# A change to a kernel

A Trainium2 kernel in raw Bass. Each change is traced through the code before it is run; then its result is given, and at the end why.

## The inputs

From the reference program:

~~~python
D_MODEL = 1024
BATCH = 1
SEQ = 256
DEPTH = 2
HEAD_DIM = 64
N_BRANCH = 4
BRANCH_WIDTH = D_MODEL // N_BRANCH
N_META = 16
BLOCK = 128
N_FRONT_PAD = BLOCK - N_META
SB_HEADS = BRANCH_WIDTH // HEAD_DIM
GLA_HEADS = BRANCH_WIDTH // HEAD_DIM
GLA_DK = HEAD_DIM // 2
GLA_DV = HEAD_DIM
GLA_LOW_RANK = 16
GLA_GATE_NORMALIZER = 16.0
ML_HEADS = BRANCH_WIDTH // HEAD_DIM
ML_DH = HEAD_DIM
CONV_WIDTH = 4
RET_HEADS = BRANCH_WIDTH // HEAD_DIM
RET_DH = HEAD_DIM
D_FF = -(-8 * D_MODEL // (3 * 256)) * 256
ROPE_BASE = 10000.0
NORM_EPS = 1e-6
IN_SPLIT_SIZES = (
    BRANCH_WIDTH, BRANCH_WIDTH, BRANCH_WIDTH,
    GLA_HEADS * GLA_DK, GLA_HEADS * GLA_DK, GLA_HEADS * GLA_DV,
    GLA_HEADS * GLA_DV, GLA_LOW_RANK,
    2 * BRANCH_WIDTH, BRANCH_WIDTH, ML_HEADS, ML_HEADS, BRANCH_WIDTH,
    BRANCH_WIDTH, BRANCH_WIDTH, BRANCH_WIDTH, BRANCH_WIDTH,
    N_BRANCH * D_MODEL,
)
IN_WIDTH = sum(IN_SPLIT_SIZES)
kernel_name = "hybrid_sb_gla_mlstm_retnet_block"
def setup_inputs(seed: int = 0) -> dict:
    key = jax.random.key(seed)
    ks = jax.random.split(key, 24)
    def nrm(k, shape, scale):
        return jax.random.normal(k, shape, F32) * scale
    def gain(k, shape):
        return 1.0 + 0.02 * jax.random.normal(k, shape, F32)
    return {
        'x': nrm(ks[0], (BATCH, SEQ, D_MODEL), 1.0),
        'meta_tokens': nrm(ks[1], (N_META, D_MODEL), 1.0),
        'norm_mix_pre': gain(ks[2], (DEPTH, D_MODEL)),
        'norm_mix_post': gain(ks[3], (DEPTH, D_MODEL)),
        'norm_ffn_pre': gain(ks[4], (DEPTH, D_MODEL)),
        'norm_ffn_post': gain(ks[5], (DEPTH, D_MODEL)),
        'w_in': nrm(ks[6], (DEPTH, D_MODEL, IN_WIDTH), D_MODEL ** -0.5),
        'gla_w_gate_up': nrm(ks[7], (DEPTH, GLA_LOW_RANK, GLA_HEADS * GLA_DK), GLA_LOW_RANK ** -0.5),
        'gla_b_gate': nrm(ks[8], (DEPTH, GLA_HEADS * GLA_DK), 0.1),
        'gla_norm': gain(ks[9], (DEPTH, GLA_HEADS * GLA_DV)),
        'ml_conv': nrm(ks[10], (DEPTH, CONV_WIDTH, 2 * BRANCH_WIDTH), CONV_WIDTH ** -0.5),
        'ml_b_i': nrm(ks[11], (DEPTH, ML_HEADS), 0.1),
        'ml_b_f': jnp.linspace(3.0, 6.0, ML_HEADS, dtype=F32)[None, :] + nrm(ks[12], (DEPTH, ML_HEADS), 0.1),
        'ml_norm': gain(ks[13], (DEPTH, BRANCH_WIDTH)),
        'ret_norm': gain(ks[14], (DEPTH, BRANCH_WIDTH)),
        'w_branch': nrm(ks[15], (DEPTH, N_BRANCH, BRANCH_WIDTH, D_MODEL), BRANCH_WIDTH ** -0.5),
        'b_merge': nrm(ks[16], (DEPTH, N_BRANCH, D_MODEL), 0.1),
        'w_out': nrm(ks[17], (DEPTH, D_MODEL, D_MODEL), D_MODEL ** -0.5),
        'ffn_w_gate': nrm(ks[18], (DEPTH, D_MODEL, D_FF), D_MODEL ** -0.5),
        'ffn_w_up': nrm(ks[19], (DEPTH, D_MODEL, D_FF), D_MODEL ** -0.5),
        'ffn_w_down': nrm(ks[20], (DEPTH, D_FF, D_MODEL), D_FF ** -0.5),
    }
def setup_inputs(seed=0):
    import zlib
    import numpy as np
    out = dict(_drawn_inputs(seed))
    spreads = {}
    factors = {'norm_ffn_post': 2.962,
     'gla_norm': 16.744,
     'ml_b_i': 64.0,
     'ml_norm': 18.404,
     'ret_norm': 18.164}
    for name, (base, spread) in spreads.items():
        noise = np.random.default_rng([zlib.crc32(name.encode()), seed]).standard_normal(out[name].shape)
        drawn = base * np.exp(spread * noise) if base else spread * noise
        out[name] = __import__('jax').numpy.asarray(drawn.astype(out[name].dtype))
    for name, factor in factors.items():
        out[name] = (out[name] * factor).astype(out[name].dtype)
    return out
~~~

## The kernel

This version passes the check below. Parts that the changes do not touch are left out, as marked.

~~~python
import itertools
from contextlib import ExitStack
import numpy as np
import concourse.bass as bass
from concourse import mybir
F32 = mybir.dt.float32
F32R = mybir.dt.float32r
ALU = mybir.AluOpType
ACT = mybir.ActivationFunctionType
ds = bass.ds
P = 128
D = 1024
KT = D // P
DEPTH = 2
META = 16
SEQ = 256
T = META + SEQ
HEADS = 4
HD = 64
DFF = 2816
FT = DFF // P
EPS = 1e-6
GLA_NORMALIZER = 16.0
NEG = -1e30
KB1, KB2 = META, META + P
SCW = 3 * P
# ... lines 27 to 30 left out
R_MIXPRE, R_MIXPOST, R_FFNPRE, R_FFNPOST, R_BGATE, R_GLAN, R_MLN, R_RETN, R_CONV, R_BMERGE = (
    0, 8, 16, 24, 32, 33, 35, 37, 39, 55)
NPAR = 87
# ... lines 34 to 38 left out
MIX_NO = {name: n for n, (name, _, _) in enumerate(MIX)}
TILES_OF = {"small": 1, "two": 2}
TURNS = ("mv", "gv", "rv", "sbv")
# ... lines 42 to 60 stand in the diff
    c["ident"][:] = np.eye(P)
    c["mean"][:] = 1.0 / D
    c["negtri"][:] = -(p[:, None] >= p[None, :]).astype(float)
    c["negones"][:] = -1
    c["eps"][:] = EPS
    r, head = p % 32, p // 32
# ... lines 67 to 70 left out
    q0 = np.arange(T)[None, :]
# ... lines 72 to 77 left out
    for h in range(HEADS):
        c["decay"][:, h * SCW:(h + 1) * SCW] = np.where(le, np.exp(log_gamma[h] * (q - p[:, None])), 0) / 8
    c["decay0"][:] = np.where(le0, np.exp(log_gamma[head][:, None] * (q0 - r[:, None])), 0) / 8
    half = HD // 2
    freq = (10000.0 ** (-np.arange(half, dtype=np.float32) / half)).astype(np.float32)
# ... lines 83 to 98 stand in the diff
           ("group", "gr"), ("load_tables", 1), ("conv", 0), ("group", "rg"), ("load_tables", 2), ("conv", 1), ("group", "gqk"),
           ("conv", 2), ("group", "rq"), ("conv", 3), ("group", "rk"), ("conv_silu",),
           ("group", "mv"), ("rot", 0), ("rot", 1),
# ... lines 102 to 135 left out
BEHIND = {
# ... lines 137 to 148 left out
    13: [("values", 2, 1), ("ret_scores0",), ("ret_scores", 0)],
    14: [("ret_scores", 1)],
# ... lines 151 to 162 stand in the diff
    29: [("branch", 3)],
    30: [("branch", 4)],
# ... lines 165 to 168 left out
def logit_place(j):
    pair, n = divmod(j // 2, 4)
# ... lines 171 to 175 left out
ROUND_AHEAD = 4
REST_AHEAD = 3
WARM_START, WARM_FIRST, WARM_NORM, WARM_PRE = 8, 4, 4, 3
RING, NORM_BANK = (0, 1, 2, 3), 5
# ... lines 180 to 184 left out
def plan_tiles():
    first, signal, place = [], [], []
# ... lines 187 to 205 left out
        turn = itertools.cycle(RING[:2])
# ... lines 207 to 238 left out
def build(nc, x, meta_tokens, norm_mix_pre, norm_mix_post, norm_ffn_pre, norm_ffn_post, w_in, gla_w_gate_up,
          gla_b_gate, gla_norm, ml_conv, ml_b_i, ml_b_f, ml_norm, ret_norm, w_branch, b_merge, w_out,
          ffn_w_gate, ffn_w_up, ffn_w_down, consts, out):
    TILE, SIGNAL, PLACE, TILE_OUT = plan_tiles()
    with ExitStack() as ctx:
        def sb(name, shape, dt=F32):
            return ctx.enter_context(nc.sbuf_tensor(name, shape, dt))
        def sem(name):
            return ctx.enter_context(nc.semaphore(name))
# ... lines 248 to 253 left out
        xh = sb("xh", [P, KT, T], F32R)
        xl = sb("xl", [P, KT, T], F32R)
        const = sb("const", [P, CONST_W])
        par = sb("par", [P, DEPTH, NPAR])
# ... lines 258 to 264 stand in the diff
        cut = {}
        at = 0
        for n, w in CONSTS:
            cut[n] = const[:, at:at + w]
            at += w
        def c3(name, n):
            return cut[name].rearrange("p (a b) -> p a b", a=n)
        def region(name, words):
            return ctx.enter_context(nc.sbuf_tensor(name, [P, words], F32))
# ... lines 274 to 299 left out
        M = dict(zip([n for n, _ in mix_spec], made))
        conv_at = b0 + sum(room(s) for _, s in mix_spec[:4])
        made, end = tenants(conv_at, [(n, s, F32) for n, s in gla_spec])
        M.update(zip([n for n, _ in gla_spec], made))
        assert end <= conv_at + 4 * 4 * (T + 3)
        (yh,), e1 = tenants(b0, [("yh", [P, 8, T], F32R)])
        (yl,), _ = tenants(e1, [("yl", [P, 8, T], F32R)])
# ... lines 307 to 314 left out
        (osq,), _ = tenants(b0, [("osq", [P, 6, T], F32)])
        (prows,), _ = tenants(b0, [("prows", [NPAR, DEPTH, P], F32)])
        (otok,), _ = tenants(b0, [("otok", [P, 2, D], F32)])
        banks = ctx.enter_context(nc.psum_tensor("banks", [P, 8, 512], F32))
        sc = [banks[:, 2 + i, :] for i in range(2)]
        ex, k0, e0, ops = (banks[:, 4 + i, :] for i in range(4))
        z_banks = [*sc, ex, e0]
        def meta_values(mix, pair):
# ... lines 323 to 332 stand in the diff
        branch_loaded = [sem(f"branch_loaded{i}") for i in range(2)]
        hi_ready, lo_ready = sem("hi_ready"), sem("lo_ready")
        half_used, tile_done = sem("half_used"), sem("tile_done")
        bank_free = [sem(f"bank_free{i}") for i in range(8)]
        first_loaded, const_loaded, par_loaded, par_late, meta_loaded, misc_set, bias_loaded = (
            sem(n) for n in ("first_loaded", "const_loaded", "par_loaded", "par_late", "meta_loaded", "misc_set", "bias_loaded"))
        x_loaded = [sem(f"x_loaded{i}") for i in range(2)]
        sq_ready = [[sem(f"sq_ready{n}_l{i}") for n in range(4)] for i in range(DEPTH)]
        out_rows, out_stored = sem("out_rows"), sem("out_stored")
        pair_done = sem("pair_done")
# ... lines 343 to 357 stand in the diff
         sb_keep, sb_p, ml_w, o_ready, o_free, den_dve, osq_ready,
         y_step, yh_ready, yl_ready, gates_ready, branch_free,
         half_ready, merge_step, mh_ready, ml_ready, ah_ready, al_ready, turn_ready, turn_free) = (per_layer(n) for n in names)
        G_MIX = [l * GROUPS for l in range(DEPTH)]
        G_LOGIT = [g + len(MIX) for g in G_MIX]
# ... lines 363 to 378 left out
        def bank_of(t):
            return banks[:, PLACE[t][0], :]
# ... lines 381 to 386 left out
        def wait_taken(eng, t, i=0, step=0):
            free, n, per = uses_of(t, step)
            eng.wait_ge(free, n + 1 + i * per)
        def group_tile(l, name):
            return TILE[l][("group", name)]
# ... lines 392 to 394 left out
                    parts[name](l, *which)
        def wait_h(eng, l, n, k):
# ... lines 397 to 402 stand in the diff
        PARAM_ROWS = [(r, src.rearrange("l (a p) -> a l p", p=P)) for r, src in (
            (R_MIXPRE, norm_mix_pre), (R_MIXPOST, norm_mix_post), (R_FFNPRE, norm_ffn_pre), (R_FFNPOST, norm_ffn_post),
# ... lines 405 to 412 left out
        def _(sp):
            def load(g, src, i=0, step=0, nk=KT):
                if g >= 2:
                    sp.wait_ge(hi_ready, 2 * (g - 1) + i * (2 * step))
                    sp.wait_ge(lo_ready, 2 * (g - 1) + i * (2 * step))
# ... lines 418 to 423 stand in the diff
                             x[0].rearrange("(b p) n -> p b n", p=P)[:, :, n * 512:n * 512 + 512]).then_inc(x_loaded[n], 16)
            load_rows(sp, PARAM_ROWS[4:7], par_loaded)
            for l in range(DEPTH):
                g = G_MIX[l]
                for name, c, kind in MIX:
                    if kind == "small":
                        load(g, cols(w_in[l], C_CODE, 32))
                        sp.dma_start(raw[g % 2][:, :, 32:64], cols(w_in[l], C_MI, 32)).then_inc(small_loaded, 16)
# ... lines 432 to 437 stand in the diff
                wo = w_out[l].rearrange("(k p) m -> p k m", p=P)
                wg = ffn_w_gate[l].rearrange("(k p) m -> p k m", p=P)
# ... lines 440 to 461 left out
            for n in range(4):
                half, b = n // 2, n % 2
# ... lines 464 to 468 left out
        def _(pe):
# ... lines 470 to 488 left out
            def features(t, g, c, mh, ml, q0, i=0, step=0):
                wh, wl = use_half(g, c, i, step)
                ps = open_tile(t, i, 2 * step)
                f = half_cols(g, c)
                for k in range(KT):
                    last = product(ps[:, 0:T - q0], wh[:, k, f], wl[:, k, f], mh[:, k, q0:], ml[:, k, q0:],
                                   k == 0, k == KT - 1)
                close_tile(last, t)
# ... lines 497 to 516 left out
            def mean_square(l, n, q0):
                t = TILE[l][f"norm{n}"]
                ps = open_tile(t)
                def tile(k):
                    pe.wait_ge(sq_ready[l][n], k + 1)
                    last = mm(ps[:, 0:T - q0], cut["mean"], sq[:, k, q0:], start=k == 0, stop=k == KT - 1)
# ... lines 523 to 533 left out
            def mean_square_first():
                t = TILE[0]["norm0"]
                ps = open_tile(t)
                pe.wait_ge(ss_ready, 10)
                mm(ps[:, 0:META], cut["mean"][0:META, :], sq[0:META, 0, 0:META], start=True, stop=True)
                for b, at in enumerate((KB1, KB2)):
                    for n in range(2):
                        last = mm(ps[:, at:at + P], cut["mean"], sq[:, 1 + 2 * b + n, 0:P], start=n == 0, stop=n == 1)
                close_tile(last, t)
            def first(l):
                g, t = G_MIX[l], group_tile(l, "small")
                assert MIX_NO["small"] == 0 and MIX_NO["mqk0"] == 1 and group_tile(l, "mqk0") == t + 1
                together([(t, g, 0), (t + 1, g + 1, 0), (t + 2, g + 1, 1)], in_step(FIRST_LAGS[l]), xh, xl, 0,
                         lambda k: pe.wait_ge(xh_ready[l], k + 1), lambda k: pe.wait_ge(xl_ready[l], k + 1))
# ... lines 548 to 554 stand in the diff
                    wait_taken(pe, group_tile(l, name) + j)
                if 0 < n < 3:
                    pe.wait_ge(turn_free[l], 2 * n)
                if n == 3:
                    pe.wait_ge(e0_free[l], 1)
                    wait_taken(pe, group_tile(l, "mqk0") + 1)
                ps, ps0 = turn_banks(name)
                for b, tok in enumerate((KB1, KB2)):
                    for j in range(2):
                        at = 256 * b + P * j
                        last = nc.tensor.transpose(ps[:, at:at + P], M["osb"][:, 2 * mix + j, tok:tok + P], cut["ident"])
                last.then_inc(turn_ready[l], 1)
                for j in range(2):
                    last = nc.tensor.transpose(ps0[0:META, P * j:P * j + P], M["osb"][:, 2 * mix + j, 0:META], cut["ident"])
                last.then_inc(turn_ready[l], 1)
            def gate(l):
                t = TILE[l][("gate",)]
# ... lines 572 to 586 stand in the diff
            def open_scores(l, mix, h):
                j = 4 * mix + h
# ... lines 589 to 595 left out
            def scores0(l, mix, qs, ks):
                d = open_scores0(l, mix)
                for h in range(HEADS):
                    i, rows = h // 2, head_rows[h]
                    last = mm(d[quad[h], 0:T], ks[rows, i, 0:32], qs[rows, i, :], start=True, stop=True)
                last.then_inc(k0_ready[l], 1)
            def scores(l, mix, i, qs, ks):
                dst = [open_scores(l, mix, 2 * i + h) for h in range(2)]
                for h in range(2):
                    mm(dst[h][:, 0:256], ks[head_rows[h], i, KB1:KB2], qs[head_rows[h], i, KB1:], start=True, stop=True)
                for h in range(2):
# ... lines 607 to 613 stand in the diff
                for h in (2 * i, 2 * i + 1):
# ... lines 615 to 620 stand in the diff
                    mm(k0[quad[h], 0:T], cut["negtri0"][quad[h], :], M["pt0"][quad[h], :], start=False, stop=False, skip_group_check=True)
                for h in heads:
                    mm(k0[quad[h], KB1:T], cut["negones"][:, 0:32], keep[:, h, 0:256], start=False, stop=False, skip_group_check=True)
# ... lines 624 to 631 left out
            def gla_scores0(l):
# ... lines 633 to 635 left out
                for h in range(HEADS):
                    mm(d[quad[h], 0:META], M["k00"][quad[h], :], M["q0"][quad[h], :], start=True, stop=True)
                    last = mm(d[quad[h], META:T], M["kr0"][quad[h], 0:32], M["qa"][quad[h], :], start=True, stop=True)
                last.then_inc(k0_ready[l], 1)
            def gla_scores(l, i):
                pe.wait_ge(ex_free[l], HEADS)
                dst = [open_scores(l, GLA, 2 * i + h) for h in range(2)]
                rows = [quad[2 * i + h] for h in range(2)]
# ... lines 644 to 649 left out
            def ml_exponent0(l):
                pe.wait_ge(ml_dve[l], 10)
                pe.wait_ge(e0_free[l], 1)
                for h in range(HEADS):
                    last = mm(e0[quad[h], 0:T], gl[:, 0:32], gr_rows[:, h, :], start=True, stop=True)
                last.then_inc(e0_ready[l], 1)
            def ml_exponent(l, h):
                pe.wait_ge(ex_free[l], HEADS + h)
                mm(ex[:, 0:256], gl[:, KB1:KB2], gr_rows[:, h, KB1:], start=True, stop=True)
                mm(ex[:, 256:SCW], gl[:, KB2:], gr_rows[:, h, KB2:], start=True, stop=True).then_inc(ex_ready[l], 1)
            def wait_p(l, mix, h):
                if mix == SB:
                    pe.wait_ge(sb_p0, l + 1)
                    pe.wait_ge(sb_p[l], h + 1)
                else:
                    pe.wait_ge(k0_free[l], mix + 1)
# ... lines 666 to 678 stand in the diff
                if n:
                    pe.wait_ge(o_free[l], n)
# ... lines 681 to 688 left out
                for h in heads:
                    last = mm(ops[head_rows[h], KB2:T], M["v"][:, 1, mix, h * HD:h * HD + HD], M["pt"][:, h, 256:SCW], start=False, stop=True)
# ... lines 691 to 701 left out
            def ret_scores0(l):
                pe.wait_ge(rot_done[l], 4)
                scores0(l, RET, M["rq"], M["rk"])
# ... lines 705 to 720 stand in the diff
                    pe.wait_ge(spread_free[l], 6)
                    pe.wait_ge(yh_ready[l], 8)
                    pe.wait_ge(yl_ready[l], 8)
                wh, wl = use_half(G_LOGIT[l] + at // 2, at % 2)
                c = at % 2 * P
                for pair in range(2):
# ... lines 727 to 729 left out
                    for n in (2 * pair, 2 * pair + 1):
                        for k in range(2):
                            last = product(branch_banks[j % 3][:, n % 2, 0:T - q0], wh[:, 2 * n + k, c:c + P], wl[:, 2 * n + k, c:c + P],
# ... lines 733 to 739 stand in the diff
                "ml_scores": lambda l, i: scores(l, ML, i, mq, mk), "ml_den": ml_den,
                "ret_scores0": ret_scores0, "ret_scores": lambda l, i: scores(l, RET, i, M["rq"], M["rk"]),
# ... lines 742 to 760 left out
            def down(l):
                q0, g, t = q_start(l), G_DOWN[l], TILE[l]["down"]
                with pe.Fori(0, 2) as i:
                    for j in range(6):
                        n = DOWN_K[j % 3]
                        for c in range(2):
                            wh, wl = use_half(g + j, c, i, 6)
                            tt = t + 2 * (j // 3) + c
# ... lines 769 to 788 left out
                nc.tensor.transpose(ps[:, 0:META], xt[0:META, 0, f], cut["ident"][0:META, 0:META])
                nc.tensor.transpose(ps[:, KB1:KB2], xt[:, 1, f], cut["ident"])
                close_tile(nc.tensor.transpose(ps[:, KB2:T], xt[:, 2, f], cut["ident"]), k)
# ... lines 792 to 795 left out
                close_tile(nc.tensor.transpose(open_tile(t)[:, 0:NPAR], prows[:, l, :], cut["ident"][0:NPAR, 0:NPAR]), t)
# ... lines 797 to 817 left out
                    last = nc.tensor.transpose(ps[:, c * P:c * P + P], hT[:, 4 * half + c, META + b * P:META + b * P + P], cut["ident"])
                close_tile(last, TILE_OUT + n)
        @block.scalar
        def _(act):
# ... lines 822 to 843 left out
            def taken(ins, t):
                ins.then_inc(bank_free[PLACE[t][0]], 1)
# ... lines 846 to 879 left out
            def first(l):
                t, half = group_tile(l, "small"), 2 * G_MIX[l] + ROUND_AHEAD
                wait_tile(act, t)
                taken(fn(M["small"][:], bank_of(t)[:, 0:T], ACT.Identity, bias=ifbias[:, l:l + 1]), t)
                round_half(half + 1)
                for j in range(2):
                    wait_tile(act, t + 1 + j)
# ... lines 887 to 909 stand in the diff
                    elif j:
                        round_half(half)
                        round_half(half + 1)
            def logit(l, j):
# ... lines 914 to 916 left out
                at = n * KT + m
                taken(fn(gates[:, at, q0:], bank_of(t)[:, 0:T - q0], ACT.Sigmoid if j >= SIGMOID_FROM else ACT.Identity,
                         bias=par[:, l, R_BMERGE + at:R_BMERGE + at + 1]), t)
                round_half(2 * G_LOGIT[l] + logit_half(j) + ROUND_AHEAD)
# ... lines 921 to 927 stand in the diff
                    wait_taken(act, TILE[l][("logit", j)])
                v = v[:, n, 0:4, q0:] if n < 4 else v[:, 0:2, 4:6, q0:]
                fn(v, v, ACT.Sigmoid).then_inc(gates_ready[l], 1)
            def gate(l):
# ... lines 932 to 951 left out
            def gla_exp_(l):
# ... lines 953 to 955 left out
                for dst, src, scale, bias in ((M["qa"], cum[:, KB1:], s, ref[:, 0:1]), (M["qb"], cum[:, KB2:], s, ref[:, 1:2]),
                                              (M["q0"], cum[:, 0:META], s, 0.0), (M["kr0"], cum[:, 0:KB2], -s, ref[:, 2:3]),
# ... lines 958 to 965 stand in the diff
            def sb_soft0(l):
                act.wait_ge(k0_ready[l], 1)
# ... lines 968 to 979 left out
            def ml_w0(l):
                act.wait_ge(e0_free[l], 2)
                fn(M["gwork2"][:], M["gwork"][:], ACT.Exp).then_inc(ml_w[l], 1)
            def ml_w_(l, h):
                act.wait_ge(ex_free[l], HEADS + h + 1)
                if h >= 2:
                    act.wait_ge(sc_free[l], 4 * ML + h - 1)
# ... lines 987 to 1006 stand in the diff
                    round_y(l, n)
            def y_rest(l, p):
                act.wait_ge(y_step[l], p + 1)
# ... lines 1010 to 1113 left out
        def _(dve):
# ... lines 1115 to 1125 left out
            def taken(ins, t):
                ins.then_inc(bank_free[PLACE[t][0]], 1)
# ... lines 1128 to 1177 left out
            def first(l):
# ... lines 1179 to 1183 left out
            def group(l, name):
# ... lines 1185 to 1187 left out
            def turn(l, name):
                mix, n = V_OF[name], TURNS.index(name)
                ps, ps0 = turn_banks(name)
                dve.wait_ge(pad_set[l], 5)
                dve.wait_ge(turn_ready[l], 2 * n + 1)
                nc.vector.tensor_copy(M["v"][:, :, mix, :], ps.rearrange("p (b c) -> p b c", b=2)).then_inc(turn_free[l], 1)
                dve.wait_ge(turn_ready[l], 2 * n + 2)
                for h in range(HEADS):
                    ins = nc.vector.tensor_copy(meta_values(mix, h // 2)[quad_real[h], h % 2 * HD:h % 2 * HD + HD], ps0[0:META, h * HD:h * HD + HD])
                ins.then_inc(turn_free[l], 1)
            def logit(l, j):
                rest_of_half(2 * G_LOGIT[l] + logit_half(j) + REST_AHEAD)
# ... lines 1200 to 1211 stand in the diff
                if j == 0:
                    for name in ("mqk0", "mqk1"):
                        for c in range(2):
                            wait_taken(dve, group_tile(l, name) + c)
                    dve.wait_ge(pad_set[l], 3)
                for t in range(4):
                    tap = par[:, l, R_CONV + 4 * j + t:R_CONV + 4 * j + t + 1]
                    src = M["conv_in"][:, t, j:j + T]
# ... lines 1220 to 1236 left out
            def ml_rows(l):
                rows, small = M["rows"], M["small"]
# ... lines 1239 to 1243 left out
                nc.vector.tensor_copy(rows[32:36, 0, :], rows[64:68, 2, :]).then_inc(ml_dve[l], 1)
                dve.wait_ge(ml_dve[l], 3)
                tt(rows[32:36, 1, :], small[32:36, :], rows[32:36, 0, :], ALU.subtract).then_inc(ml_dve[l], 1)
                dve.wait_ge(ml_dve[l], 4)
                scan(rows[32:36, 2, :], rows[32:36, 1, :], rows[32:36, 1, :], 0.0, ALU.max, ALU.max).then_inc(ml_dve[l], 1)
                dve.wait_ge(ml_dve[l], 5)
                nc.vector.tensor_copy(gl[0:4, :], rows[32:36, 1, :]).then_inc(ml_dve[l], 1)
# ... lines 1251 to 1256 stand in the diff
                    dve.wait_ge(gla_exp[l], n + 1)
                    tt(dst[:], dst[:], src[:, c:c + dst.shape[1]], ALU.mult).then_inc(gla_ops[l], 1)
            def wait_spent(l, mix, pair):
                dve.wait_ge(o_ready[l], 2 * (mix - 1) + pair + 1)
            def sb_keep_head(l, h):
                dve.wait_ge(sb_soft[l], 3 * (h + 2))
                stt(M["pt"][:, h, :], z_banks[h][:, 0:SCW], 0.0, M["sb2"][:, h % 2, :], ALU.max, ALU.add).then_inc(sc_free[l], 1)
                dve.wait_ge(sc_free[l], h + 1)
                tt(M["pt"][:, h, :], M["pt"][:, h, :], cut["mask_lt"], ALU.mult).then_inc(sb_keep[l], 1)
            pt, pt0, sa = M["pt"], M["pt0"], M["sa"]
# ... lines 1267 to 1297 left out
            def ml_p0(l):
                dve.wait_ge(k0_ready[l], ML + 1)
                dve.wait_ge(ml_w[l], 1)
                wait_spent(l, ML, 1)
                stt(pt0[:], k0[:, 0:T], ML_SCALE, M["gwork2"][:], ALU.mult, ALU.mult).then_inc(k0_free[l], 1)
            def ml_p(l, h):
                j = 4 * ML + h
                dve.wait_ge(sc_ready[l], j + 1)
                dve.wait_ge(ml_w[l], h + 2)
                wait_spent(l, ML, h // 2)
# ... lines 1308 to 1316 stand in the diff
                tt(pt0[:], k0[:, 0:T], cut["decay0"], ALU.mult).then_inc(k0_free[l], 1)
            def ret_p(l, h):
# ... lines 1319 to 1321 left out
                tt(pt[:, h, :], sc[j % 2][:, 0:SCW], c3("decay", 4)[:, h, :], ALU.mult).then_inc(sc_free[l], 1)
            def head_var(l):
# ... lines 1324 to 1346 stand in the diff
                q0 = q_start(l)
                dve.wait_ge(mh_ready[l], m + 1)
                tt(gathered_l[:, m, q0:], acc[:, m % 2, q0:], gathered_h[:, m, q0:].bitcast(F32), ALU.subtract).then_inc(ml_ready[l], 1)
            def branch(l, m):
                q0 = q_start(l)
                at = 2 * G_LOGIT[l] + branch_half(m)
# ... lines 1353 to 1418 left out
                for j in range(2 * NDOWN):
                    rest_of_half(2 * G_DOWN[l] + j + REST_AHEAD)
# ... lines 1421 to 1430 stand in the diff
                ts(gr_rows[0:4, h, :], ones[0:4, :], cut["ident"][0:4, h:h + 1], None, ALU.mult).then_inc(misc_set, 1)
            pads(0)
# ... lines 1433 to 1455 left out
        def _(pool):
            tt = nc.gpsimd.tensor_tensor
# ... lines 1458 to 1495 left out
~~~

## The check

Each version is built for the chip and then run in the instruction-level simulator with its race detector on. The run must end, and the outputs must be finite and agree with the reference within bounds. A version can fail by a data race, a semaphore race, a deadlock, NaN or inf, wrong values, a read of memory that it has not written, or a refusal by the build. The simulator fills memory that was never written with NaN and refuses most reads of bytes that still belong to an earlier tile. The race detector takes semaphore waits and drains, with what follows from them, as order. Queue order serves between TensorE's matmuls and transposes, except in the row-tile case below; on another engine it does not order a compute instruction's write after an earlier compute instruction's read, whatever the distance. It also counts as data races, when nothing orders them, two engines on one PSUM bank and 32-partition quadrant, reads included; two matmuls from different row tiles of one tiling mode into one bank and quadrant; and two Pool instructions in which different Q7 cores both read or both write the same 16 partitions, the cores being counted from each operand's start partition. A wait on an engine's compute instruction covers its earlier compute instructions. Most reads of SBUF or PSUM bytes last written under another tensor's name are refused, padding included.

## Change 1, to the kernel above

~~~diff
--- before.py
+++ after.py
@@ -42,19 +42,23 @@
 SB, GLA, ML, RET = range(4)
 NORM_ORDER = (4, 5, 2, 3, 6, 7)
 ML_SCALE = HD ** -0.5
+QUERY_ONLY = ("gr", "rg", "mo")
+SWAP_BEHIND = {"rv": "rq", "sbq": "rk"}
 V_OF = {"sbv": SB, "gv": GLA, "mv": ML, "rv": RET}
 NLOGIT, NBRANCH, NOUT, NGU, NDOWN = 16, 4, 4, FT, 12
 ALONE = 26
 MERGING = NLOGIT + NBRANCH
 GROUPS = len(MIX) + NLOGIT + NBRANCH + NOUT + NGU + NDOWN
 DOWN_K = (8, 8, 6)
-CONSTS = [("ident", 128), ("mean", 128), ("eps", 1), ("negtri", 128), ("negones", 128), ("perm", 128), ("negtri0", 32),
+CONSTS = [("ident", 128), ("mean", 128), ("eps", 1), ("negtri", 128), ("negones", 128), ("negtri0", 32),
           ("mask_lt", SCW), ("neg_lt", SCW), ("neg_le", SCW), ("mask_le", SCW),
           ("mask_lt0", T), ("neg_lt0", T), ("neg_le0", T), ("mask_le0", T),
           ("decay", 4 * SCW), ("decay0", T), ("cos", T), ("sin", T),
-          ("headsum", 6 * 12), ("headbc", 6 * P), ("denind", 16), ("denind0", 4), ("negind", 4)]
+          ("headsum", 3 * 32), ("headbc", 6 * P), ("denind", 32), ("negind", 4)]
 CONST_FIRST = 257
 CONST_W = sum(w for _, w in CONSTS)
+def head_row(pair, i):
+    return 32 * (2 * pair + i) if pair < 2 else 32 * (pair - 2) + 1 + i
 def constants():
     c = {n: np.zeros((P, w), np.float64) for n, w in CONSTS}
     p = np.arange(P)
@@ -83,16 +87,13 @@
     ang = (np.arange(T, dtype=np.float32)[None, :] * freq[:, None]).astype(np.float32).astype(np.float64)
     c["cos"][:] = np.tile(np.cos(ang), (4, 1))
     c["sin"][:] = np.tile(np.concatenate([-np.sin(ang), np.sin(ang)]), (2, 1))
-    other = np.where(p % HD < half, p + half, p - half)
-    c["perm"][other, p] = 1
+    c["headsum"][:HD, 0] = c["headsum"][HD:, 32] = 1.0 / HD
+    c["headsum"][:HD, 64 + 1] = c["headsum"][HD:, 64 + 2] = 1.0 / HD
     for pair in range(6):
         for i in range(P):
-            j = 2 * pair + i // HD
-            c["headsum"][i, pair * 12 + j] = 1.0 / HD
-            c["headbc"][j, pair * P + i] = 1
+            c["headbc"][head_row(pair, i // HD), pair * P + i] = 1
+    c["denind"][:, 0] = 1
     for h in range(HEADS):
-        c["denind"][:, h * 4 + h] = 1
-        c["denind0"][:, h] = head == h
         c["negind"][32 + h, h] = -1
     return np.concatenate([c[n] for n, _ in CONSTS], axis=1).astype(np.float32)
 PROJECT = [("first",), ("group", "mqk1"), ("gate",), ("load_tables", 0), ("silu_tables",),
@@ -151,12 +152,7 @@
     15: [("values", 3, 0)],
     16: [("values", 3, 1)],
     17: [("headsum",)],
-    19: [("headbc", 0)],
-    20: [("headbc", 1)],
-    21: [("headbc", 2)],
-    22: [("headbc", 3)],
-    23: [("headbc", 4)],
-    24: [("headbc", 5)],
+    19: [("headbc",)],
     26: [("branch", 0)],
     27: [("branch", 1)],
     28: [("branch", 2)],
@@ -258,7 +254,7 @@
         ifbias = sb("ifbias", [P, DEPTH])
         wgate = sb("wgate", [P, DEPTH, P])
         glaref = sb("glaref", [P, 4])
-        dm2 = sb("dm2", [12, T])
+        dm2 = sb("dm2", [P, T])
         ones = sb("ones", [P, T])
         gl = sb("gl", [P, T])
         gr_rows = sb("gr_rows", [P, HEADS, T])
@@ -323,10 +319,11 @@
             if pair == 0:
                 return M["v0"][:, mix, :]
             return M["v0b" if mix in (SB, RET) else "v0c"][:, mix // 3 if mix in (SB, RET) else mix - GLA, :]
+        def turned_of(name):
+            return M["sa"] if name == "rq" else M["sb2"]
         def turn_banks(name):
             return (ops, k0) if name == "sbv" else (sc[0], sc[1])
-        rot_banks = [ex, e0]
-        spread_banks = sc
+        spread_banks = [banks[:, 2 + p, :] for p in range(6)]
         branch_banks = [banks[:, 2 + 2 * i:4 + 2 * i, :] for i in range(3)]
         raw_loaded = [sem(f"raw_loaded{i}") for i in range(2)]
         small_loaded = sem("small_loaded")
@@ -343,15 +340,16 @@
         ss_ready = sem("ss_ready")
         mo_ready, den_abs, hrstd_ready, hlog_ready, sb_p0, sb_keep0, den_ready, ml_em = (
             sem(n) for n in ("mo_ready", "den_abs", "hrstd_ready", "hlog_ready", "sb_p0", "sb_keep0", "den_ready", "ml_em"))
+        em_spread, swapped = sem("em_spread"), {name: sem(f"swapped_{name}") for name in ("rq", "rk")}
         names = """
-            rot_ready rot_free spread_ready spread_free sq_summed
+            rot_sin spread_ready spread_free sq_summed
             silu_ready silu_scaled rstd_ready xn_ready xh_ready xl_ready post_scaled h_ready pad_set
             rot_cos rot_done conv_step conv_done gla_soft gla_dve gla_exp gla_ops ml_soft ml_dve
             sc_ready sc_free ex_ready ex_free k0_ready k0_free e0_ready e0_free sb_soft sb_keep
             sb_p ml_w o_ready o_free den_dve osq_ready
             y_step yh_ready yl_ready gates_ready branch_free half_ready merge_step mh_ready
             ml_ready ah_ready al_ready turn_ready turn_free""".split()
-        (rot_ready, rot_free, spread_ready, spread_free,
+        (rot_sin, spread_ready, spread_free,
          sq_summed, silu_ready, silu_scaled, rstd_ready, xn_ready, xh_ready, xl_ready, post_scaled, h_ready,
          pad_set, rot_cos, rot_done, conv_step, conv_done, gla_soft, gla_dve, gla_exp, gla_ops, ml_soft,
          ml_dve, sc_ready, sc_free, ex_ready, ex_free, k0_ready, k0_free, e0_ready, e0_free, sb_soft,
@@ -397,6 +395,8 @@
             eng.wait_ge(h_ready[l], n // 2 * KT + k + 1)
         def q_start(l):
             return META if l == DEPTH - 1 else 0
+        def group_start(l, name):
+            return q_start(l) if name in QUERY_ONLY else 0
         head_rows = [slice(HD * (h % 2), HD * (h % 2) + HD) for h in range(HEADS)]
         quad = [slice(32 * h, 32 * h + 32) for h in range(HEADS)]
         quad_real = [slice(32 * h, 32 * h + META) for h in range(HEADS)]
@@ -418,6 +418,12 @@
                 sp.dma_start(raw[g % 2][:, 0:nk, 0:src.shape[2]], src).then_inc(raw_loaded[g % 2], 16)
             def cols(w, c, n=256):
                 return w.rearrange("(k p) n -> p k n", p=P)[:, :, c:c + n]
+            def swap(l, name):
+                for j in range(2):
+                    wait_taken(sp, group_tile(l, name) + j)
+                for at in range(0, P, HD):
+                    for to, src in ((at, at + 32), (at + 32, at)):
+                        sp.dma_start(turned_of(name)[to:to + 32, :, 0:T], M[name][src:src + 32, :, :]).then_inc(swapped[name], 16)
             sp.dma_start(xt[0:META, 0, :], meta_tokens).then_inc(meta_loaded, 16)
             for n in range(2):
                 sp.dma_start(xt[:, 1:3, n * 512:n * 512 + 512],
@@ -432,6 +438,8 @@
                         sp.dma_start(raw[g % 2][:, :, 64:128], cols(w_in[l], C_MF, 64)).then_inc(small_loaded, 16)
                     else:
                         load(g, cols(w_in[l], c))
+                    if name in SWAP_BEHIND:
+                        swap(l, SWAP_BEHIND[name])
                     g += 1
                 wm = w_in[l].rearrange("(k p) n -> p k n", p=P)
                 wb = w_branch[l].rearrange("n (k p) m -> p (n k) m", p=P)
@@ -548,7 +556,7 @@
             def group(l, name):
                 g, t = G_MIX[l] + MIX_NO[name], group_tile(l, name)
                 for j in range(2):
-                    features(t + j, g, j, xh, xl, 0)
+                    features(t + j, g, j, xh, xl, group_start(l, name))
             def turn(l, name):
                 mix, n = V_OF[name], TURNS.index(name)
                 for j in range(2):
@@ -572,15 +580,6 @@
                 wait_taken(pe, group_tile(l, "small"))
                 pe.wait_ge(bias_loaded, 48)
                 close_tile(mm(open_tile(t)[:, 0:T], wgate[:, l, :], M["small"][:], start=True, stop=True), t)
-            def rot(l, i):
-                name = ("rq", "rk")[i // 2]
-                pe.wait_ge(const_loaded, 48)
-                wait_taken(pe, group_tile(l, name) + i % 2)
-                if i == 0:
-                    wait_taken(pe, group_tile(l, "mqk1"))
-                if i >= 2:
-                    pe.wait_ge(rot_free[l], i - 1)
-                mm(rot_banks[i % 2][:, 0:T], cut["perm"], M[name][:, i % 2, :], start=True, stop=True).then_inc(rot_ready[l], 1)
             def logit(l, j):
                 n = logit_half(j)
                 features(TILE[l][("logit", j)], G_LOGIT[l] + n // 2, n % 2, xh, xl, q_start(l))
@@ -607,7 +606,7 @@
                     mm(dst[h][:, 256:SCW], ks[head_rows[h], i, KB2:], qs[head_rows[h], i, KB2:], start=True, stop=True).then_inc(sc_ready[l], 1)
             def sb_scores(l, i):
                 qs, ks = M["sbq"], M["sbk"]
-                pe.wait_ge(rot_free[l], 4)
+                pe.wait_ge(rot_done[l], 4)
                 pe.wait_ge(turn_free[l], 6)
                 for h in (2 * i, 2 * i + 1):
                     mm(z_banks[h][:, 0:256], ks[head_rows[h], i, KB1:KB2], qs[head_rows[h], i, KB1:], start=True, stop=False)
@@ -615,6 +614,7 @@
                     mm(z_banks[h][:, 256:SCW], ks[head_rows[h], i, KB2:], qs[head_rows[h], i, KB2:], start=False, stop=True).then_inc(sc_ready[l], 1)
             def sb_exponent(l, i):
                 keep, heads = M["pt"], (2 * i, 2 * i + 1)
+                pe.wait_ge(const_loaded, 48)
                 pe.wait_ge(sb_keep0, l + 1)
                 pe.wait_ge(sb_keep[l], 2 * i + 2)
                 for h in heads:
@@ -666,13 +666,14 @@
                     pe.wait_ge(sc_free[l], 4 * mix + h + 1)
             def ml_den(l):
                 pe.wait_ge(e0_free[l], 2)
-                den = c3("denind", 4)
-                wait_p(l, ML, 0)
-                mm(e0[0:4, 0:T], cut["denind0"], M["pt0"][:], start=True, stop=False)
                 for h in range(HEADS):
                     wait_p(l, ML, h)
-                    mm(e0[0:4, KB1:T], den[:, h, :], M["pt"][:, h, 0:256], start=False, stop=False)
-                    last = mm(e0[0:4, KB2:T], den[:, h, :], M["pt"][:, h, 256:SCW], start=False, stop=h == 3)
+                for h in range(HEADS):
+                    mm(e0[quad[h], 0:T], cut["denind"][quad[h], :], M["pt0"][quad[h], :], start=True, stop=False)
+                for h in range(HEADS):
+                    mm(e0[quad[h], KB1:T], cut["denind"], M["pt"][:, h, 0:256], start=False, stop=False)
+                for h in range(HEADS):
+                    last = mm(e0[quad[h], KB2:T], cut["denind"], M["pt"][:, h, 256:SCW], start=False, stop=True)
                 last.then_inc(den_ready, 1)
             def values(l, mix, pair):
                 n = 2 * mix + pair
@@ -705,16 +706,23 @@
             def headsum(l):
                 t = TILE[l][("headsum",)]
                 ps = open_tile(t)
-                for p in range(6):
-                    pe.wait_ge(osq_ready[l], 6)
-                    last = mm(ps[0:12, 0:T], c3("headsum", 6)[:, p, :], osq[:, p, :], start=p == 0, stop=p == 5)
+                total = c3("headsum", 3)
+                pe.wait_ge(osq_ready[l], 6)
+                for g in range(HEADS):
+                    mm(ps[quad[g], 0:T], total[:, g % 2, :], osq[:, g // 2, :], start=True, stop=False)
+                for g in range(HEADS):
+                    last = mm(ps[quad[g], 0:T], total[:, 2, :], osq[:, 2 + g, :], start=False, stop=True)
                 close_tile(last, t)
-            def headbc(l, p):
+            def headbc(l):
                 pe.wait_ge(hrstd_ready, l + 1)
                 pe.wait_ge(sc_free[l], 4 * HEADS)
-                if p >= 2:
-                    pe.wait_ge(spread_free[l], p - 1)
-                mm(spread_banks[p % 2][:, 0:T], c3("headbc", 6)[:, p, :], M["rows"][:, 0, :], start=True, stop=True).then_inc(spread_ready[l], 1)
+                pe.wait_ge(ex_free[l], 2 * HEADS)
+                pe.wait_ge(k0_free[l], 4)
+                pe.wait_ge(den_abs, l + 1)
+                pe.wait_ge(o_free[l], 8)
+                for p in range(6):
+                    rows = slice(HD * p, HD * p + HD) if p < 2 else quad[p - 2]
+                    mm(spread_banks[p][:, 0:T], c3("headbc", 6)[rows, p, :], M["rows"][rows, 0, :], start=True, stop=True).then_inc(spread_ready[l], 1)
             def branch(l, m):
                 q0, at = q_start(l), branch_half(m)
                 if m == 0:
@@ -733,7 +741,7 @@
                                            yh[:, 2 * n + k, q0:], yl[:, 2 * n + k, q0:], k == 0, k == 1)
                     last.then_inc(half_used if pair else pair_done, 1)
             parts = {
-                "first": first, "group": group, "turn": turn, "gate": gate, "rot": rot, "logit": logit, "headsum": headsum, "headbc": headbc,
+                "first": first, "group": group, "turn": turn, "gate": gate, "logit": logit, "headsum": headsum, "headbc": headbc,
                 "sb_scores0": sb_scores0, "sb_scores": sb_scores,
                 "sb_exponent": sb_exponent, "gla_scores0": gla_scores0, "gla_scores": gla_scores,
                 "ml_exponent0": ml_exponent0, "ml_exponent": ml_exponent, "ml_scores0": ml_scores0,
@@ -887,23 +895,23 @@
                     taken(fn(M["conv_in"][:, j, 3:], bank_of(t + 1 + j)[:, 0:T], ACT.Copy), t + 1 + j)
                     round_half(half + 2 + j)
             def group(l, name):
-                t = group_tile(l, name)
+                t, q0 = group_tile(l, name), group_start(l, name)
                 half = 2 * (G_MIX[l] + MIX_NO[name]) + ROUND_AHEAD
                 for j in range(2):
                     wait_tile(act, t + j)
-                    ps = bank_of(t + j)[:, 0:T]
+                    ps = bank_of(t + j)[:, 0:T - q0]
                     if name == "mqk1":
                         ins = fn(M["conv_in"][:, 3 - j, 3:], ps, ACT.Copy)
                     elif name == "gqk":
                         ins = fn((M["gq"], M["gk"])[j][:], ps, ACT.Copy, scale=(HD // 2) ** -0.5 if j == 0 else 1.0)
                     elif name in ("gr", "rg"):
-                        ins = fn(M[name][:, j, :], ps, ACT.Silu)
+                        ins = fn(M[name][:, j, q0:], ps, ACT.Silu)
                     elif name == "sbq":
-                        ins = fn(M["sbq"][:, j, :], ps, ACT.Copy, scale=HD ** -0.5)
+                        ins = fn(M["sbq"][:, j, q0:], ps, ACT.Copy, scale=HD ** -0.5)
                     elif name in V_OF:
                         ins = fn(M["osb"][:, 2 * V_OF[name] + j, :], ps, ACT.Copy)
                     else:
-                        ins = fn(M[name][:, j, :], ps, ACT.Copy)
+                        ins = fn(M[name][:, j, q0:], ps, ACT.Copy)
                     taken(ins, t + j)
                     if name != "mqk1":
                         round_half(half + j)
@@ -921,7 +929,8 @@
             def mo_sigmoid(l):
                 for j in range(2):
                     wait_taken(act, group_tile(l, "mo") + j)
-                fn(M["mo"][:], M["mo"][:], ACT.Sigmoid).then_inc(mo_ready, 1)
+                gate = M["mo"][:, :, q_start(l):]
+                fn(gate, gate, ACT.Sigmoid).then_inc(mo_ready, 1)
             def gate_sigmoid(l, n):
                 q0, v = q_start(l), gates[:].rearrange("p (n m) t -> p n m t", n=4)
                 for j in (8 + 2 * n, 8 + 2 * n + 1) if n < 4 else (18, 19):
@@ -958,8 +967,12 @@
                                               (M["kr1"], cum[:, KB1:], -s, ref[:, 3:4]), (M["k00"], cum[:, 0:32], -s, 0.0)):
                     fn(dst[:], src, ACT.Exp, scale=scale, bias=bias).then_inc(gla_exp[l], 1)
             def ml_em_(l):
-                act.wait_ge(ml_dve[l], 11)
-                fn(M["rows"][0:4, 1, :], M["rows"][32:36, 0, :], ACT.Exp, scale=-1.0).then_inc(ml_em, 1)
+                rows = M["rows"]
+                act.wait_ge(ml_dve[l], 12)
+                fn(rows[32:36, 0, :], rows[32:36, 0, :], ACT.Exp, scale=-1.0).then_inc(ml_em, 1)
+                act.wait_ge(ml_em, l + 1)
+                for h in range(HEADS):
+                    act.dma_start(rows[32 * h:32 * h + 1, 1, :], rows[32 + h:33 + h, 0, :]).then_inc(em_spread, 16)
             def take_out(l, n):
                 act.wait_ge(o_ready[l], n + 1)
                 fn(M["osb"][:, n, :], ops[:, 0:T], ACT.Copy).then_inc(o_free[l], 1)
@@ -987,20 +1000,21 @@
                 fn(M["sb2"][:, h % 2, :], M["sa"][:, h % 2, :], ACT.Exp).then_inc(ml_w[l], 1)
             def den_abs_(l):
                 act.wait_ge(den_ready, l + 1)
-                act.wait_ge(ml_em, l + 1)
-                fn(M["rows"][0:4, 0, :], e0[0:4, 0:T], ACT.Abs).then_inc(den_abs, 1)
+                act.wait_ge(em_spread, 64 * (l + 1))
+                fn(M["rows"][:, 0, :], e0[:, 0:T], ACT.Abs).then_inc(den_abs, 1)
             def head_square(l, p):
                 n = NORM_ORDER[p]
                 act.wait_ge(o_free[l], n + 1)
                 fn(osq[:, p, :], M["osb"][:, n, :], ACT.Square).then_inc(osq_ready[l], 1)
             def head_rstd(l):
-                r = M["rows"][0:12, 0, :]
+                r = M["rows"][:, 0, :]
                 wait_taken(act, TILE[l][("headsum",)])
                 fn(r, r, ACT.Ln).then_inc(hlog_ready, 1)
                 act.wait_ge(hlog_ready, l + 1)
                 fn(r, r, ACT.Exp, scale=-0.5).then_inc(hrstd_ready, 1)
             def round_y(l, n):
-                fn(yh[:, n, :], M["osb"][:, n, :], ACT.Copy).then_inc(yh_ready[l], 1)
+                q0 = q_start(l)
+                fn(yh[:, n, q0:], M["osb"][:, n, q0:], ACT.Copy).then_inc(yh_ready[l], 1)
             def y_plain(l):
                 for n in range(2):
                     act.wait_ge(o_free[l], n + 1)
@@ -1200,12 +1214,12 @@
             def rot(l, i):
                 name = ("rq", "rk")[i // 2]
                 v = M[name][:, i % 2, :]
-                turned = M["sa"][:, i % 2, 0:T]
+                turned = turned_of(name)[:, i % 2, 0:T]
                 dve.wait_ge(const_loaded, 48)
-                dve.wait_ge(rot_ready[l], i + 1)
-                tt(turned, rot_banks[i % 2][:, 0:T], cut["sin"], ALU.mult).then_inc(rot_free[l], 1)
+                dve.wait_ge(swapped[name], 64 * (l + 1))
+                tt(turned, turned, cut["sin"], ALU.mult).then_inc(rot_sin[l], 1)
                 tt(v, v, cut["cos"], ALU.mult).then_inc(rot_cos[l], 1)
-                dve.wait_ge(rot_free[l], i + 1)
+                dve.wait_ge(rot_sin[l], i + 1)
                 dve.wait_ge(rot_cos[l], i + 1)
                 tt(v, v, turned, ALU.add).then_inc(rot_done[l], 1)
             def conv(l, j):
@@ -1251,6 +1265,8 @@
                 for h in range(HEADS):
                     ts(gr_rows[32:36, h, :], rows[32:36, 2, :], cut["negind"][32:36, h:h + 1], None, ALU.mult).then_inc(ml_dve[l], 1)
                 tt(rows[32:36, 0, :], rows[32:36, 0, :], rows[32:36, 2, :], ALU.add).then_inc(ml_dve[l], 1)
+                dve.wait_ge(ml_dve[l], 10)
+                nc.vector.memset(rows[:, 1, :], 1.0).then_inc(ml_dve[l], 1)
             def gla_decay(l):
                 for n, (dst, src, c) in enumerate(((M["qa"], M["gq"], KB1), (M["qb"], M["gq"], KB2), (M["q0"], M["gq"], 0),
                                                    (M["kr0"], M["gk"], 0), (M["kr1"], M["gk"], KB1), (M["k00"], M["gk"], 0))):
@@ -1308,9 +1324,9 @@
                 stt(pt[:, h, :], sc[j % 2][:, 0:SCW], ML_SCALE, M["sb2"][:, h % 2, :], ALU.mult, ALU.mult).then_inc(sc_free[l], 1)
             def den_square(l):
                 dve.wait_ge(den_abs, l + 1)
-                tt(M["rows"][0:4, 2, :], M["rows"][0:4, 0, :], M["rows"][0:4, 1, :], ALU.max).then_inc(den_dve[l], 1)
+                tt(M["rows"][:, 2, :], M["rows"][:, 0, :], M["rows"][:, 1, :], ALU.max).then_inc(den_dve[l], 1)
                 dve.wait_ge(den_dve[l], 1)
-                tt(dm2[0:4, :], M["rows"][0:4, 2, :], M["rows"][0:4, 2, :], ALU.mult).then_inc(den_dve[l], 1)
+                tt(dm2[:], M["rows"][:, 2, :], M["rows"][:, 2, :], ALU.mult).then_inc(den_dve[l], 1)
             def ret_p0(l):
                 wait_spent(l, RET, 1)
                 dve.wait_ge(k0_ready[l], RET + 1)
@@ -1324,23 +1340,24 @@
                 t = TILE[l][("headsum",)]
                 wait_tile(dve, t)
                 dve.wait_ge(den_dve[l], 2)
-                taken(stt(M["rows"][0:12, 0, :], dm2[:], EPS, bank_of(t)[0:12, 0:T], ALU.mult, ALU.add), t)
+                taken(stt(M["rows"][:, 0, :], dm2[:], EPS, bank_of(t)[:, 0:T], ALU.mult, ALU.add), t)
             def rest_of_y(l, i, n):
                 dve.wait_ge(yh_ready[l], i + 1)
-                tt(yl[:, n, :], M["osb"][:, n, :], yh[:, n, :].bitcast(F32), ALU.subtract).then_inc(yl_ready[l], 1)
+                q0 = q_start(l)
+                tt(yl[:, n, q0:], M["osb"][:, n, q0:], yh[:, n, q0:].bitcast(F32), ALU.subtract).then_inc(yl_ready[l], 1)
             def y_plain(l):
                 rest_of_y(l, 0, 0)
                 rest_of_y(l, 1, 1)
             def y_rest(l, p):
-                osb, n = M["osb"], NORM_ORDER[p]
+                osb, n, q0 = M["osb"], NORM_ORDER[p], q_start(l)
                 row, gate = {GLA: (R_GLAN, "gr"), ML: (R_MLN, "mo"), RET: (R_RETN, "rg")}[n // 2]
                 dve.wait_ge(spread_ready[l], p + 1)
-                stt(osb[:, n, :], osb[:, n, :], par[:, l, row + n % 2:row + n % 2 + 1], spread_banks[p % 2][:, 0:T],
+                stt(osb[:, n, q0:], osb[:, n, q0:], par[:, l, row + n % 2:row + n % 2 + 1], spread_banks[p][:, q0:T],
                     ALU.mult, ALU.mult).then_inc(spread_free[l], 1)
                 dve.wait_ge(spread_free[l], p + 1)
                 if gate == "mo":
                     dve.wait_ge(mo_ready, l + 1)
-                tt(osb[:, n, :], osb[:, n, :], M[gate][:, n % 2, :], ALU.mult).then_inc(y_step[l], 1)
+                tt(osb[:, n, q0:], osb[:, n, q0:], M[gate][:, n % 2, q0:], ALU.mult).then_inc(y_step[l], 1)
                 rest_of_y(l, p + 2, n)
             by_branch = gates[:].rearrange("p (n m) t -> p n m t", n=4)
             def rest_of_merged(l, m):
@@ -1421,10 +1438,9 @@
             nc.vector.memset(ifbias[:], 0.0).then_inc(misc_set, 1)
             nc.vector.memset(ones[:], 1.0).then_inc(misc_set, 1)
             nc.vector.memset(wgate[:], 0.0).then_inc(misc_set, 1)
-            nc.vector.memset(dm2[:], 1.0).then_inc(misc_set, 1)
             nc.vector.memset(gl[:], 0.0).then_inc(misc_set, 1)
             nc.vector.memset(gr_rows[:], 0.0).then_inc(misc_set, 1)
-            dve.wait_ge(misc_set, 6)
+            dve.wait_ge(misc_set, 5)
             nc.vector.memset(gl[32:36, :], 1.0).then_inc(misc_set, 1)
             dve.wait_ge(first_loaded, 16)
             for h in range(HEADS):
~~~

### Trace

1. The hunks, in order.
- Constants: `perm` and `denind0` go; `headsum` becomes 3×32 wide, `denind` 32; `head_row`, `QUERY_ONLY` and `SWAP_BEHIND` are new.
- Schedule: six `headbc` steps become one at slot 19.
- `dm2` grows to [P, T]; its memset goes and the `misc_set` wait drops from 6 to 5.
- `turned_of`: rq uses `sa`, rk uses `sb2`. `spread_banks` becomes banks 2 to 7; `rot_banks` goes.
- Semaphores: `em_spread`, `swapped`, `rot_sin` are new; `rot_ready`, `rot_free` go.
- SP: `swap`, four SBUF-to-SBUF DMAs per name.
- PE: `group` starts at `group_start`; `rot` goes; `sb_scores` waits on `rot_done`; `sb_exponent` waits on `const_loaded`; `ml_den` (bank 6), `headsum` and `headbc` are rewritten by quadrant.
- ACT: `group`, `mo_sigmoid`, `round_y` use `q0:`; `ml_em_` works in place and issues four DMAs; `den_abs_`, `head_rstd` cover 128 partitions.
- DVE: `rot` reads the swapped copy; memset of `rows[:, 1, :]`; `den_square`, `head_var` cover 128 partitions; `rest_of_y`, `y_rest` use `q0:`.

2. Start-up counts. The memsets before the wait are ifbias, ones, wgate, gl, gr_rows: five, matching `wait_ge(misc_set, 5)`. The total falls by one. The diff adjusts no other `misc_set` wait, and any such wait lies in lines left out. `PROJECT` still holds `("rot", 0)` while PE's `parts` loses "rot"; the dispatcher's condition is in lines 392 to 394, left out.

3. `swap`. For `at` = 0 and 64 the pairs (to, src) are (0,32), (32,0), (64,96), (96,64). The old `perm` took p+32 when p % 64 < 32, otherwise p−32, so the values agree. Four DMAs × 16 = 64 per name and layer, and DVE waits for `64 * (l + 1)`, the full count. The source is ordered by `wait_taken(sp, ...)` on both tiles, which ACT's copy into `M[name]` increments. DVE's in-place `tt(v, v, cos)` comes after the `swapped` wait, so the DMA has finished reading.

4. Is the destination of layer 1's swap free? Layer 0's last readers of `sa` and `sb2` are `ml_w_` on ACT and `ml_p` on DVE. ACT's copy of layer 1's rq covers its earlier instructions. It also depends on layer 1's `xh`, which follows `y_rest` on DVE, itself after `ml_p`. Within the layer, `sb_scores` now waits `rot_done` 4, which covers all four adds that read `turned`, and the `sb_soft` writes of `sb2` follow those scores through `sc_ready`.

5. `ml_em_`. `ml_rows` counts: 6 at the `gl` copy, 7 to 10 for `gr_rows`, 11 for the add, 12 for the memset. The memset writes `rows[:, 1, :]`; its readers are the scan, the `gl` copy and anything among the first ten, all covered by `wait_ge(ml_dve[l], 10)`. The add touches planes 0 and 2 only. ACT waits for 12, takes Exp in place, waits `ml_em`, then DMAs partition 32+h of plane 0 to partition 32h of plane 1. `den_abs_` overwrites plane 0 only after `em_spread` reaches 64(l+1).

6. `ml_den`. Loop 1: `mm(e0[quad[h], 0:T], cut["denind"][quad[h], :], M["pt0"][quad[h], :], start=True)`. For h = 0..3 the operands start at partitions 0, 32, 64, 96, with K = 32 and output quadrant h: tiles (0,0), (32,32), (64,64), (96,96), each on its own quadrant of bank 6. Loop 2 has K = 128, M = 32, row tile 0, adding into quadrant h. For h = 1 bank 6, quadrant 1 is thus written by a 32-row tile at row 32, then by a 128-row matmul with no wait between. Is that two row tiles of one tiling mode? The modes are 32×32 and 128×32, and the check's rule names one mode only; across them queue order holds. `start=True` clears bits only on its own quadrant (the Trainium skill, PSUM — Partial Sum Buffer), so the four groups are independent. Row 32h holds head h's sum, other rows 0, and all 128 partitions are written before the Abs.

7. `headsum`. All eight matmuls have K = 128 and differ by column tile only. Loop 1: g=0 puts pair 0 head 0 in row 0, g=1 pair 0 head 1 in row 32, g=2 and 3 pair 1 in rows 64 and 96. Loop 2 with `total[:, 2, :]` (columns 65, 66, locally 1, 2) puts pair 2+g in rows 32g+1, 32g+2. `head_row` gives 0, 32, 64, 96 and 32(pair−2)+1+i: a match. `NORM_ORDER` starts 4, 5, the ML pairs, whose rows carry `dm2` from the denominator. Elsewhere max(0, 1)² = 1, as the old memset gave. Unused rows hold EPS, so Ln and Exp stay finite.

8. `headbc` operands. p=0: rows 0:64, bank 2; p=1: rows 64:128, bank 3; p=2..5: rows 0:32, 32:64, 64:96, 96:128 into banks 4, 5, 6, 7. The ones for pair 0 sit in rows 0, 32, for pair 1 in 64, 96, for pair 5 in 97, 98, each inside its slice. Different row tiles of one tiling mode may not write one bank and quadrant with nothing to order them (the Trainium skill, PSUM — Partial Sum Buffer), and here each has its own bank. The start partitions here, 0 and 64 for the 64-row slices and 0, 32, 64 and 96 for the 32-row ones, are legal tile positions; `gla_scores0` already takes operands at 96.

9. Are banks 2 to 7 free at `headbc`? Banks 2, 3 (`sc`): `sc_free` 16 covers `ret_p`, the last. Bank 4 (`ex`): `ex_free` 8 covers `ml_exponent` h=3. Bank 5 (`k0`): `k0_free` 4 equals `mix + 1` for RET. Bank 6 (`e0`): `den_abs`. Bank 7 (`ops`): `o_free` 8. The `headsum` tile, wherever placed, is read by `head_var`, which `hrstd_ready` follows through `wait_taken`. Could a logit tile land in banks 2 or 3 meanwhile? `plan_tiles` shows `cycle(RING[:2])`, banks 0 and 1; the rest is left out.

10. Readers of the spread banks. `y_rest` p waits `spread_ready` p+1 and reads bank 2+p while PE writes 3+p onward: different banks. Matmuls complete in program order (the Trainium skill, TensorE: Matmul & The Clock Gate), so the count names the right one. `branch` reuses banks 2 to 7 after `spread_free` 6.

11. Removed PE `rot`. Its `const_loaded` wait reappears in `sb_exponent`, first user of `negtri`; `ml_den`, `headsum`, `headbc` come later on PE. Its wait on the mqk1 tile guarded bank 4 for rot's own write; `sb_scores` now writes that bank behind `rot_done`, which follows ACT's rq/rk copies and so the earlier mqk1 copy.

12. Narrowing in layer 1, q0 = 16. `features` writes `ps[:, 0:256]` and ACT reads the same columns into `[16:]`. `mo_sigmoid`, `y_rest`, `round_y`, `rest_of_y` and `branch` all read `q0:`, so columns 0:16 of gr, rg, mo, yh, yl have no printed reader. `silu_tables` is left out.

13. SP stalls. The rq swap sits after the rv load and the rk swap after the sbq load; both groups' weights, and those of the group whose half ACT rounds between the two tiles (`ROUND_AHEAD`, 4 halves on), were loaded earlier in `PROJECT` order, so their tiles do not need a later load. The full `MIX` order is left out.

14. Weighing. No printed line shows a fault. The riskiest new access is `headbc` writing six banks at once, closed by its six waits, followed by the mode change in `ml_den`, ordered by the TensorE queue. The open points are the unseen `misc_set` waits, the dispatcher and the tile plan. The forecast is a pass.

Verdict before the run: it passes the check (chance of passing: 62 in 100).

### Result

The version passed the check. It also gave the right result on a Trainium2 chip.

## Why change 1 passed

A near version read memory that it had not written, or went out of bounds:

~~~text
RuntimeError: Attempt to read data for sbuf tensor rq_56 (id: 33) accessed memory that's potentially conflicting with
  - ah_87 (line 275, 
~~~

From that version to this one:

~~~diff
--- before.py
+++ after.py
@@ -43,5 +43,5 @@
 NORM_ORDER = (4, 5, 2, 3, 6, 7)
 ML_SCALE = HD ** -0.5
-QUERY_ONLY = ("gr", "rg", "rq", "mo", "sbq")
+QUERY_ONLY = ("gr", "rg", "mo")
 SWAP_BEHIND = {"rv": "rq", "sbq": "rk"}
 V_OF = {"sbv": SB, "gv": GLA, "mv": ML, "rv": RET}
@@ -930,5 +930,6 @@
                 for j in range(2):
                     wait_taken(act, group_tile(l, "mo") + j)
-                fn(M["mo"][:], M["mo"][:], ACT.Sigmoid).then_inc(mo_ready, 1)
+                gate = M["mo"][:, :, q_start(l):]
+                fn(gate, gate, ACT.Sigmoid).then_inc(mo_ready, 1)
             def gate_sigmoid(l, n):
                 q0, v = q_start(l), gates[:].rearrange("p (n m) t -> p n m t", n=4)
@@ -1013,5 +1014,6 @@
                 fn(r, r, ACT.Exp, scale=-0.5).then_inc(hrstd_ready, 1)
             def round_y(l, n):
-                fn(yh[:, n, :], M["osb"][:, n, :], ACT.Copy).then_inc(yh_ready[l], 1)
+                q0 = q_start(l)
+                fn(yh[:, n, q0:], M["osb"][:, n, q0:], ACT.Copy).then_inc(yh_ready[l], 1)
             def y_plain(l):
                 for n in range(2):
@@ -1342,18 +1344,19 @@
             def rest_of_y(l, i, n):
                 dve.wait_ge(yh_ready[l], i + 1)
-                tt(yl[:, n, :], M["osb"][:, n, :], yh[:, n, :].bitcast(F32), ALU.subtract).then_inc(yl_ready[l], 1)
+                q0 = q_start(l)
+                tt(yl[:, n, q0:], M["osb"][:, n, q0:], yh[:, n, q0:].bitcast(F32), ALU.subtract).then_inc(yl_ready[l], 1)
             def y_plain(l):
                 rest_of_y(l, 0, 0)
                 rest_of_y(l, 1, 1)
             def y_rest(l, p):
-                osb, n = M["osb"], NORM_ORDER[p]
+                osb, n, q0 = M["osb"], NORM_ORDER[p], q_start(l)
                 row, gate = {GLA: (R_GLAN, "gr"), ML: (R_MLN, "mo"), RET: (R_RETN, "rg")}[n // 2]
                 dve.wait_ge(spread_ready[l], p + 1)
-                stt(osb[:, n, :], osb[:, n, :], par[:, l, row + n % 2:row + n % 2 + 1], spread_banks[p][:, 0:T],
+                stt(osb[:, n, q0:], osb[:, n, q0:], par[:, l, row + n % 2:row + n % 2 + 1], spread_banks[p][:, q0:T],
                     ALU.mult, ALU.mult).then_inc(spread_free[l], 1)
                 dve.wait_ge(spread_free[l], p + 1)
                 if gate == "mo":
                     dve.wait_ge(mo_ready, l + 1)
-                tt(osb[:, n, :], osb[:, n, :], M[gate][:, n % 2, :], ALU.mult).then_inc(y_step[l], 1)
+                tt(osb[:, n, q0:], osb[:, n, q0:], M[gate][:, n % 2, q0:], ALU.mult).then_inc(y_step[l], 1)
                 rest_of_y(l, p + 2, n)
             by_branch = gates[:].rearrange("p (n m) t -> p n m t", n=4)
~~~

The change holds because every tensor narrowed in layer 1 has only narrowed printed readers, and `rq` is not narrowed. The line that keeps it right is `QUERY_ONLY = ("gr", "rg", "mo")`.

In the last layer `q_start` is `META`, 16. For a listed name ACT's `group` writes only `M[name][:, j, q0:]`, columns 16 to 271. The near version also listed "rq" and "sbq", so columns 0 to 15 of `rq` went unwritten in layer 1. Three readers take the full width: `swap` (`M[name][src:src + 32, :, :]`), DVE's `rot` (`M[name][:, i % 2, :]`) and `scores0` (`qs[rows, i, :]`).

The message names `rq_56` against `ah_87`: those bytes were last written as `ah`, likely in layer 0's FFN. It does not name the instruction; the `swap` DMA is likely, since `rot` waits on `swapped`. The deciding rule is the check's, and the message shows it for this read: most reads of bytes last written under another tensor's name are refused.

The original kernel was safe because `group` rewrote `M[name][:, j, :]` in every layer. This version keeps that width for `rq`, whose `group_start` is 0. For the three names still listed, `mo_sigmoid` and `y_rest` now read `q0:`; the near version's full-width reads there would likely have been refused later (not run).

The trace in hindsight. Step 12 came nearest to the deciding point: it matched the `q0:` writes of gr, rg and mo to their readers. It did not ask why `rq` and `sbq` stay out of `QUERY_ONLY`, and step 3 did not check that all 272 columns read by `swap` are written; step 14 ranked `headbc` riskiest instead.

These rested on left-out lines or a guess: step 4 (other tenants of `sa` and `sb2`, the `sb_soft` writes), step 9 (tile plan), step 11 (mqk1's bank, "first user of `negtri`") and step 13 (`MIX` order). The pass settles the doubts on the `misc_set` waits, the dispatcher, the tile plan, `silu_tables` and SP stalls.

To carry over. When a change narrows the columns written to a tensor that shares its bytes with other tenants, list every reader of each narrowed name, new DMAs included, and check that none reads wider than the write in that layer. Check also that names with a full-width reader stay out of the narrowing list.
